# A change to a kernel

A Trainium2 kernel in raw Bass for eight cores. Each change is traced through the code before it is run; then its result is given, and at the end why.

## The inputs

From the reference program:

~~~python
D_MODEL = 1024
BATCH = 8
SEQ = 2048
DEPTH = 1
DEC_BATCH = 128
DEC_SEQ = 8
PAST_LEN = 2048
PAGE_SIZE = 128
HEAD_DIM = 64
H_FOX = 8
H_DIFF = 4
V_DIFF = 2 * HEAD_DIM
W_FOX = H_FOX * HEAD_DIM
W_DIFF_QK = H_DIFF * 2 * HEAD_DIM
W_DIFF_V = H_DIFF * V_DIFF
D_FF = -(-8 * D_MODEL // (3 * 256)) * 256
Q_BLOCK = 128
ALPHA = (2 * DEPTH) ** 0.25
BETA = (8 * DEPTH) ** -0.25
LN_EPS = 1e-5
NEG_INF = -1e30
FORGET_BIAS_INIT = 3.0
COL_SPLITS = (W_FOX, W_FOX, W_FOX, H_FOX, W_DIFF_QK, W_DIFF_QK, W_DIFF_V, D_MODEL, D_MODEL)
D_IN = sum(COL_SPLITS)
def setup_inputs(seed: int = 0) -> dict:
    key = jax.random.key(seed)
    ks = jax.random.split(key, 40)
    n_pages = PAST_LEN // PAGE_SIZE
    n_used = DEC_BATCH * n_pages
    n_phys = (5 * n_used) // 4
    def nrm(k, shape, scale=1.0):
        return jax.random.normal(k, shape, jnp.float32) * scale
    page_table = jax.random.permutation(ks[0], n_phys)[:n_used].reshape(DEC_BATCH, n_pages).astype(jnp.int32)
    return {
        "x_prompt": nrm(ks[1], (BATCH, SEQ, D_MODEL)),
        "x_sample": nrm(ks[2], (DEC_BATCH, DEC_SEQ, D_MODEL)),
        "c_prompt": nrm(ks[3], (BATCH, D_MODEL)),
        "c_sample": nrm(ks[4], (DEC_BATCH, D_MODEL)),
        "cache_k_fox": nrm(ks[5], (DEPTH, n_phys, PAGE_SIZE, H_FOX, HEAD_DIM)),
        "cache_v_fox": nrm(ks[6], (DEPTH, n_phys, PAGE_SIZE, H_FOX, HEAD_DIM)),
        "cache_logf_fox": jax.nn.log_sigmoid(FORGET_BIAS_INIT + nrm(ks[7], (DEPTH, n_phys, PAGE_SIZE, H_FOX))),
        "cache_k_diff": nrm(ks[8], (DEPTH, n_phys, PAGE_SIZE, H_DIFF, 2, HEAD_DIM)),
        "cache_v_diff": nrm(ks[9], (DEPTH, n_phys, PAGE_SIZE, H_DIFF, V_DIFF)),
        "page_table": page_table,
        "w_ada": nrm(ks[10], (DEPTH, D_MODEL, 6 * D_MODEL), 0.5 * D_MODEL ** -0.5),
        "b_ada": nrm(ks[11], (DEPTH, 6 * D_MODEL), 0.01),
        "w_in": nrm(ks[12], (DEPTH, D_MODEL, D_IN), D_MODEL ** -0.5),
        "b_forget": FORGET_BIAS_INIT + nrm(ks[13], (DEPTH, H_FOX), 0.1),
        "lambda_q1": nrm(ks[14], (DEPTH, HEAD_DIM), 0.1),
        "lambda_k1": nrm(ks[15], (DEPTH, HEAD_DIM), 0.1),
        "lambda_q2": nrm(ks[16], (DEPTH, HEAD_DIM), 0.1),
        "lambda_k2": nrm(ks[17], (DEPTH, HEAD_DIM), 0.1),
        "subln_gain": 1.0 + nrm(ks[18], (DEPTH, V_DIFF), 0.02),
        "w_branch_a": nrm(ks[19], (DEPTH, W_FOX, D_MODEL), BETA * W_FOX ** -0.5),
        "w_branch_b": nrm(ks[20], (DEPTH, W_DIFF_V, D_MODEL), BETA * W_DIFF_V ** -0.5),
        "w_out": nrm(ks[21], (DEPTH, D_MODEL, D_MODEL), BETA * D_MODEL ** -0.5),
        "ln1_gain": 1.0 + nrm(ks[22], (DEPTH, D_MODEL), 0.02),
        "ln1_bias": nrm(ks[23], (DEPTH, D_MODEL), 0.02),
        "w_ffn_gate": nrm(ks[24], (DEPTH, D_MODEL, D_FF), BETA * D_MODEL ** -0.5),
        "w_ffn_up": nrm(ks[25], (DEPTH, D_MODEL, D_FF), BETA * D_MODEL ** -0.5),
        "w_ffn_down": nrm(ks[26], (DEPTH, D_FF, D_MODEL), BETA * D_FF ** -0.5),
        "ln2_gain": 1.0 + nrm(ks[27], (DEPTH, D_MODEL), 0.02),
        "ln2_bias": nrm(ks[28], (DEPTH, D_MODEL), 0.02),
    }
~~~

## The kernel

This version passes the check below. Parts that the changes do not touch are left out, as marked.

~~~python
from contextlib import ExitStack
import numpy as np
import concourse.bass as bass
import concourse.mybir as mybir
from concourse.bass_utils import run_bass_kernel_spmd
F32 = mybir.dt.float32
BF16 = mybir.dt.bfloat16
I32 = mybir.dt.int32
AF = mybir.ActivationFunctionType
ALU = mybir.AluOpType
AX = mybir.AxisListType
NCORES = 8
D = 1024
KC = 8
T = 2048
DFF = 2816
FC = 22
DIN = 5128
NR = 17
ALPHA = 2.0 ** 0.25
LN_EPS = 1e-5
# ... lines 22 to 26 left out
NW, NP = 5, 7
LAG = 3
# ... lines 29 to 68 stand in the diff
        self.sem = nc.alloc_semaphore(name)
        self.n = 0
        self.at = {}
        self.last = None
    def up(self, *event, by=1):
        self.n += by
        self.at[event] = self.n
        self.last = event
        return self.sem, by
    def alias(self, *event):
        self.at[event] = self.n
# ... lines 80 to 89 left out
    def wait_ge(self, count, *event):
        value = count.at[event]
        if value > self.passed.get(count, 0):
            self.passed[count] = value
            self.eng.wait_ge(count.sem, value)
# ... lines 95 to 110 left out
        self.scalar_tensor_tensor, self.reciprocal, self.reduce_sum = eng.scalar_tensor_tensor, eng.reciprocal, eng.reduce_sum
# ... lines 112 to 116 left out
def build_program(n_phys):
    nc = bass.Bass("TRN2", target_bir_lowering=False)
    def din(name, shape, dt=F32):
        return nc.dram_tensor(name, list(shape), dt, kind="ExternalInput").ap()
    def dout(name, shape, dt=F32):
        return nc.dram_tensor(name, list(shape), dt, kind="ExternalOutput").ap()
# ... lines 123 to 133 left out
    w_fg = din("w_fg", [D, DFF]); w_fu = din("w_fu", [D, DFF]); w_fd = din("w_fd", [DFF, D])
# ... lines 135 to 140 left out
    mod = nc.dram_tensor("mod", [NR, 4 * D], F32, kind="Internal").ap()
    zkeep = nc.dram_tensor("zkeep", [T, D], F32, kind="Internal").ap()
# ... lines 143 to 160 stand in the diff
            return [("ABs", n - 131)]
# ... lines 162 to 170 stand in the diff
            te = e + 1e-3 * (k + 1)
            WUSE += [(te, te, x) for x in item_blocks(n)]
# ... lines 173 to 175 left out
            elif n < 128:
# ... lines 177 to 181 left out
    ORDER = []
    for n, (use, free, x) in enumerate(WUSE):
        ORDER.append((max(use - WLEAD, WUSE[n - NW][1] if n >= NW else -1e6), 0, x))
    for n, (use, x) in enumerate(PUSE):
        ORDER.append((max(use - PLEAD, ss_at[(n - NP) // 4] if n >= NP else -1e6), 1, ("keys", n)))
        ORDER.append((max(pv_at[n // 4] - PLEAD, pv_at[(n - NP) // 4] if n >= NP else -1e6), 1, ("vals", n)))
    for x in range(11):
        ORDER.append((pv_at[63] + 1 if x < 7 else tail_at[135] + 1, 2, ("WD", x)))
    ORDER.sort(key=lambda o: o[0])
    ORDER = [o[2] for o in ORDER]
    WPLACE = {}
    for x in ORDER:
        if x[0] not in ("keys", "vals", "WD"):
            WPLACE[x] = len(WPLACE)
    WLIST = list(WPLACE)
# ... lines 197 to 199 left out
    for ph in (P1F, P1D):
        for nm, b in ph:
# ... lines 202 to 209 left out
            if nm[0] == "V":
                for t in [] if s else range(16):
                    STAGE[(base, t)] = len(STAGE)
                if s or ph is P1F:
                    STAGE[(base, S)] = len(STAGE)
    STAGED = list(STAGE)
    GATED = [(f, c) for p in range(4) for c in range(4) for f in (2 * p, 2 * p + 1)]
    SWILIST = [(hf, f, c) for hf in range(2) for f in range(FC) for c in (2 * hf, 2 * hf + 1) + ((S,) if hf else ())]
# ... lines 218 to 224 stand in the diff
            return es.enter_context(nc.sbuf_tensor(name, list(shape), dt))
        ident_f = sb("ident_f", [128, 128]); ident_b = sb("ident_b", [128, 128], BF16)
# ... lines 227 to 233 left out
        small = sb("small", [128, 48]); stat = sb("stat", [128, 32]); bnst = sb("bnst", [128, 12])
# ... lines 235 to 259 left out
        mrow = [r1d[0:NR, 3072 + i * 256:3328 + i * 256] for i in range(2)]
# ... lines 261 to 285 left out
        oAB = r4[:, 6144:8192].rearrange("p (j d) -> p j d", d=512)
# ... lines 287 to 308 left out
        filled = Count(nc, "psum_filled")
        by_act = Count(nc, "written_by_act"); by_dve = Count(nc, "written_by_dve"); by_pool = Count(nc, "written_by_pool")
# ... lines 311 to 332 left out
        def pe_program(pe):
            held, turn, ring_now = {}, {"g": 0, "s": 0, "o": 0}, ["g"]
            def fill(ring, freed, *key):
                b = RINGS[ring][turn[ring] % len(RINGS[ring])]
                turn[ring] += 1
                if b in held:
                    pe.wait_ge(held[b][0], *held[b][1])
                held[b] = (freed, key)
                bank[key] = b
                return psum[b]
# ... lines 343 to 351 left out
            def w256(*x):
                return weights(*x)[:, :].rearrange("p (k n) -> p k n", n=256)
            def w512(*x):
                return weights(*x)[:, :].rearrange("p (k n) -> p k n", n=512)
            def accumulate(out, pairs):
                for i, (l, r) in enumerate(pairs):
                    ins = pe.matmul(out, lhsT=l, rhs=r, start=(i == 0), stop=(i == len(pairs) - 1))
                return ins
            def done(*x):
                filled.alias("done", *x)
            def score(u):
# ... lines 363 to 365 left out
                for j in range(4):
                    s = pslot(4 * u + j)
                    pe.wait_ge(k_got[s], 4 * u + j)
                    for blk in range(8):
# ... lines 370 to 377 stand in the diff
                pe.matmul(p_[:, 0:1], lhsT=accS[:, :], rhs=ones_f[:, 0:1], start=True, stop=True).then_inc(*filled.up("acc", b))
# ... lines 379 to 382 left out
            def values(u):
                b, pg = u // 4, u % 4
# ... lines 385 to 392 left out
                filled.alias("pv", u)
                if pg == 3:
                    pe.wait_ge(by_dve, "PTnew", 7)
# ... lines 396 to 401 stand in the diff
                if n == 1:
                    pe.wait_ge(by_dve, "oAs")
                    p_ = fill("g", by_act, "oTs")
# ... lines 405 to 407 left out
                if 2 <= n < 6:
                    w = w256("ABs", n - 2)
                    pe.wait_ge(by_act, "oTs")
                    p_ = fill("g", by_dve, "br", S, n - 2)
                    for q in range(2):
                        for br in range(2):
                            c0 = (2 * q + br) * 128
                            ins = accumulate(p_[:, c0:c0 + 128], [(w[:, 4 * br + k, q * 128:(q + 1) * 128], oTs[:, 4 * br + k, :]) for k in range(4)])
                    ins.then_inc(*filled.up("br", S, n - 2))
                    done("ABs", n - 2)
                if n == 6:
                    pe.wait_ge(by_dve, "mTs", 3)
                    for h in range(2):
                        ws = [w512("WOs", 2 * h + i) for i in range(2)]
                        p_ = fill("g", by_dve, "out", S, h)
                        accumulate(p_[:, :], [(mTs[:, k, :], ws[k // 4][:, k % 4, :]) for k in range(8)]).then_inc(*filled.up("out", S, h))
                        done("WOs", 2 * h)
                        done("WOs", 2 * h + 1)
                if n == 7:
                    back(S)
            def items(ph, i):
                for n in AT.get((ph, i), ()):
                    if n < 128 and even(n):
                        score(n // 2)
# ... lines 432 to 438 stand in the diff
            pe.wait_ge(by_dve, "cT")
            p_ = fill("g", by_dve, "modT")
            for b in (4, 5, 6, 7, 0, 1, 2, 3):
                w = w256("ada", b)
# ... lines 443 to 445 left out
                ins.then_inc(*filled.up("ada", b))
                done("ada", b)
            filled.alias("modT")
            def project(ph, i):
# ... lines 450 to 466 left out
                else:
                    ws = [w512(nm, x) for x in range(2)]
# ... lines 469 to 512 left out
            def attend(X):
                nm = "AB"[X]
                V = Vf if X == 0 else Vd
# ... lines 516 to 525 left out
                for i in range(len(PAIRS) + LAG):
                    if i < len(PAIRS):
                        c, p, kb = PAIRS[i]
# ... lines 529 to 541 left out
                    c, p, kb = PAIRS[i]
                    j0, last = max(0, kb - 4 * c), 4 * c + 3
                    if kb == 0:
                        for x in range(2 if X == 0 else 3):
                            o_[x] = fill("o", by_dve, "o", X, c, p, x)
                        pe.wait_ge(by_dve, "V" + nm, 4 * c + 3)
# ... lines 548 to 551 left out
                    for x in range(2):
                        for j in range(j0, 4):
                            if X == 0:
                                out, first, end = o_[x][:, j * 65:(j + 1) * 65], j == 0, j == 3
                            elif j < 3:
# ... lines 557 to 559 left out
                            ins = pe.matmul(out, lhsT=PT[i % NPT][:, x, j * 128:(j + 1) * 128], rhs=V[:, kb, 2 * p + x if X == 0 else p, :],
                                            start=kb == 0 and first, stop=kb == last and end, skip_group_check=True)
# ... lines 562 to 571 stand in the diff
            def rows(b):
                w = w256("ada", b)
                p_ = single(by_dve, "rows", b)
                accumulate(p_[0:NR, 0:256], [(cT[:, k, :], w[:, k, :]) for k in range(KC)]).then_inc(*filled.up("rows", b))
                done("ada", b)
            def branch(i):
                p, c = i // 4, i % 4
                ga, gb, ab = w256("GA", p), w256("GB", p), w256("AB", p)
                for f in (2 * p, 2 * p + 1):
                    q = slice((f % 2) * 128, (f % 2 + 1) * 128)
                    t = slice(c * 512, (c + 1) * 512)
                    for br, w in ((0, ga), (1, gb)):
                        p_ = fill("g", by_act, "gate", f, c, br)
                        accumulate(p_[:, :], [(w[:, k, q], hT[:, k, t]) for k in range(KC)]).then_inc(*filled.up("gate", f, c, br))
# ... lines 586 to 606 left out
            def outproj(t):
                for h in range(2):
                    ws = [w512("WO", 2 * h + i) for i in range(2)]
                    if h == 0:
                        pe.wait_ge(by_dve, "m", 7, t // 4)
                    p_ = fill("g", by_dve, "out", t, h)
                    accumulate(p_[:, :], [(mT[:, k, t * 128:(t + 1) * 128], ws[k // 4][:, k % 4, :]) for k in range(8)]).then_inc(*filled.up("out", t, h))
                if t == 15:
# ... lines 615 to 629 stand in the diff
                        if h == 0:
                            pe.wait_ge(wd_got, "all")
                            pe.wait_ge(by_dve, "a", FC - 1, S if t == S else t // 4)
                        p_ = fill("g", by_dve, "down", t, h)
                        accumulate(p_[:, :], [((aTs[:, f, :] if t == S else aT(f)[:, (t % 8) * 128:(t % 8 + 1) * 128]), wd[:, f, h * 512:(h + 1) * 512])
# ... lines 635 to 659 left out
        def act_program(act):
# ... lines 661 to 669 left out
            def items(ph, i):
                for n in AT.get((ph, i), ()):
                    u = n // 2
                    if n < 128 and even(n):
                        act.wait_ge(by_dve, "sadd", u)
                        if u >= 2:
                            act.wait_ge(filled, "pv", u - 2)
                            act.wait_ge(by_dve, "psum", u - 2)
                        act.activation(out=PTs[u % 2], in_=tmpS[u % 2].rearrange("p (j c) -> p j c", c=128), func=AF.Exp).then_inc(*by_act.up("sexp", u))
                    elif (n < 128 and u % 4 == 0 and u) or n == 128:
                        b = u // 4 - 1
                        act.wait_ge(filled, "sel", b)
                        if b:
                            act.wait_ge(o_got, b - 1)
                        act.copy(out=osel, in_=ps("sel", b)[0:16, :]).then_inc(*by_act.up("sel", b))
                    elif n == 130:
                        act.wait_ge(filled, "oTs")
                        act.copy(out=oTs, in_=ps("oTs")[:, :].bitcast(BF16).rearrange("p (k t) -> p k t", t=128)).then_inc(*by_act.up("oTs"))
                    elif n == 135:
                        normal(S, zs)
                    elif n == 136:
# ... lines 691 to 697 stand in the diff
                act.wait_ge(by_dve, "ln1", t)
                act.activation(out=z, in_=z, func=AF.Identity, scale=stat[:, s0 + 2:s0 + 3], bias=stat[:, s0 + 3:s0 + 4]).then_inc(*by_act.up("zn", t))
# ... lines 700 to 703 left out
            def h_by_features(c):
                for k in range(0, KC, 2):
                    i = c * 8 + k
                    act.wait_ge(x_got[i % NX], c, k)
                    act.activation(out=hT[:, k, c * 512:(c + 1) * 512], in_=xin[i % NX], func=AF.Identity, bias=modT[:, SH1 + k, 0:1],
                                   scale=modT[:, SC1 + k, 0:1]).then_inc(*by_act.up("hT", c, k))
# ... lines 710 to 741 left out
                                     in_=ps("bias", hf, q)[:, :].rearrange("p (q b g) -> p q b g", b=8, g=16)).then_inc(*by_act.up("bias", hf, q))
# ... lines 743 to 746 left out
            def attend(X):
                for i in range(len(PAIRS) + LAG):
                    if i < len(PAIRS):
                        c, p, kb = PAIRS[i]
# ... lines 751 to 754 left out
                        if X == 0:
                            for x in range(2):
                                act.activation(out=PT[i % NPT][:, x, j0 * 128:512], in_=ps("e", X, i, x)[:, 0:(4 - j0) * 128], func=AF.Exp,
                                               bias=biasF[:, c, kb, 2 * p + x:2 * p + x + 1], scale=1.0).then_inc(*by_act.up("e", X, i, x))
                        else:
                            b = bank.get(("e", X, i, 0), 4)
                            act.activation(out=PT[i % NPT][:, :, j0 * 128:512],
                                           in_=psall[:, b * 512:(b + 2) * 512].rearrange("p (x q) -> p x q", q=512)[:, :, 0:(4 - j0) * 128], func=AF.Exp,
                                           bias=biasD[:, c, kb, p:p + 1], scale=1.0).then_inc(*by_act.up("e", X, i, 1))
                            by_act.alias("e", X, i, 0)
# ... lines 765 to 775 stand in the diff
                    act.copy(out=QT[:, 4 * X + k, c * 512:(c + 1) * 512], in_=ps("oT", X, c, k)[:, :].bitcast(BF16)[:, 0:512]).then_inc(
                        *by_act.up("oT", X, c, k))
            def branch(i):
                p, c = i // 4, i % 4
                for f in (2 * p, 2 * p + 1):
                    u = 2 * (i // 4 * 4 + c) + f % 2
                    for br in range(2):
# ... lines 783 to 785 left out
                        act.activation(out=gate[u % 2][br], in_=ps("gate", f, c, br)[:, :], func=AF.Tanh, scale=0.5).then_inc(*by_act.up("gate", f, c, br))
# ... lines 787 to 806 left out
                    act.activation(out=sg[u % 2][:, 0:n], in_=ps("gu", f, c, 0)[:, 0:n], func=AF.Silu).then_inc(*by_act.up("gu", f, c, 0))
# ... lines 808 to 840 left out
        def dve_program(dve):
            def own():
                dve.wait_ge(by_dve, *by_dve.last)
            v3 = lambda ap: ap.rearrange("p (s q) -> p s q", q=8)
            hq = lambda ap: ap.rearrange("p j (h q) -> p j h q", q=8)
            def items(ph, i):
                for n in AT.get((ph, i), ()):
                    u = n // 2
                    b, pg = u // 4, u % 4
                    if n < 128 and even(n):
                        tv = tmpS[u % 2].rearrange("p (j c) -> p j c", c=128)
                        sv = ps("sadd", u)[:, :].rearrange("p (j c) -> p j c", c=128)
                        dve.wait_ge(filled, "ss", u)
                        if u == 0:
                            own()
                            dve.wait_ge(by_act, "bias", 1, 1)
                        if u >= 2:
                            dve.wait_ge(by_act, "sexp", u - 2)
                        dve.tensor_tensor(out=hq(tv[:, :, 0:64]), in0=hq(sv[:, :, 0:64]),
                                          in1=biasAll[:, :, b, pg * 4:pg * 4 + 4].rearrange("p h g -> p g h").unsqueeze(3).to_broadcast([128, 4, 8, 8]), op=ALU.add)
# ... lines 861 to 868 stand in the diff
                        if pg == 0:
                            if b:
                                dve.wait_ge(filled, "acc", b - 1)
                            dve.reduce_sum(out=accS[:, :], in_=by_key, axis=AX.X).then_inc(*by_dve.up("psum", u))
                        else:
                            own()
                            dve.reduce_sum(out=pgsum[:, :], in_=by_key, axis=AX.X).then_inc(*by_dve.up("pgsum", u))
                            own()
                            dve.tensor_tensor(out=accS[:, :], in0=accS[:, :], in1=pgsum[:, :], op=ALU.add).then_inc(*by_dve.up("psum", u))
                        if pg == 3:
# ... lines 879 to 886 stand in the diff
                dve.wait_ge(filled, "acc", b)
                own()
                dve.reciprocal(out=small[:, 40:41], in_=ps("rl", b)[:, 0:1]).then_inc(*by_dve.up("rl", b))
                own()
                if b:
                    dve.wait_ge(filled, "sel", b - 1)
                dve.scalar_tensor_tensor(out=om, in0=psum[1][:, :], scalar=small[:, 40:41], in1=maskrow[:, :], op0=ALU.mult, op1=ALU.mult).then_inc(
                    *by_dve.up("om", b))
            def tail(n):
# ... lines 896 to 913 left out
                if n == 1:
                    dve.wait_ge(bcs_got, "sc2")
                    dve.scalar_tensor_tensor(out=Gs, in0=sc2s, scalar=1.0, in1=Gs, op0=ALU.add, op1=ALU.mult).then_inc(*by_dve.up("Gs0"))
                    dve.scalar_tensor_tensor(out=Bs, in0=sc2s, scalar=1.0, in1=Bs, op0=ALU.add, op1=ALU.mult).then_inc(*by_dve.up("Bs0"))
                    dve.tensor_scalar_mul(out=g1s, in0=g1s, scalar1=0.5).then_inc(*by_dve.up("g1s"))
                    own()
                    dve.tensor_tensor(out=Bs, in0=Bs, in1=sh2s, op=ALU.add).then_inc(*by_dve.up("GBs"))
                if 2 <= n < 6:
# ... lines 922 to 926 left out
                    dve.scalar_tensor_tensor(out=htmps[:, 0:512].rearrange("p (x t) -> p x t", t=128), in0=gts[:, 4 * p:4 * p + 4, :], scalar=1.0,
                                             in1=ps("br", S, p)[:, :].rearrange("p (x t) -> p x t", t=128), op0=ALU.add, op1=ALU.mult).then_inc(
                        *by_dve.up("br", S, p))
                    own()
                    dve.tensor_tensor(out=mTs[:, 2 * p:2 * p + 2, :], in0=br[:, :, 0, :], in1=br[:, :, 1, :], op=ALU.add).then_inc(*by_dve.up("mTs", p))
                if n == 6:
                    dve.wait_ge(xs2_got, "xs")
                    residual(S, zs, ltmps, g1s)
                    affine(S, zs, htmps, h2bs, Gs, Bs)
            def rsqrt(x, y, a, *event):
                own()
                dve.tensor_scalar(out=y.bitcast(I32), in0=x.bitcast(I32), scalar1=1, scalar2=None, op0=ALU.logical_shift_right).then_inc(*by_dve.up("half", *event))
                own()
                dve.tensor_scalar(out=y.bitcast(I32), in0=y.bitcast(I32), scalar1=-1.0, scalar2=float(0x5f3759df), op0=ALU.mult, op1=ALU.add)
                dve.tensor_scalar_mul(out=x, in0=x, scalar1=-0.5).then_inc(*by_dve.up("guess", *event))
                for i in range(3):
                    own()
                    dve.tensor_tensor(out=a, in0=y, in1=y, op=ALU.mult).then_inc(*by_dve.up("yy", i, *event))
                    own()
                    dve.tensor_tensor(out=a, in0=a, in1=x, op=ALU.mult).then_inc(*by_dve.up("xyy", i, *event))
                    own()
                    dve.scalar_tensor_tensor(out=y, in0=a, scalar=1.5, in1=y, op0=ALU.add, op1=ALU.mult).then_inc(*by_dve.up("newton", i, *event))
            def moments(z, s0, *event):
                for h in range(2):
                    ins = dve.bn_stats(out=bnst[:, h * 6:(h + 1) * 6], in_=z[:, h * 512:(h + 1) * 512])
                ins.then_inc(*by_dve.up("bn", *event))
                own()
                dve.bn_aggr(out=stat[:, s0:s0 + 2], in_=bnst[:, :]).then_inc(*by_dve.up("mean", *event))
# ... lines 955 to 962 stand in the diff
                    dve.scalar_tensor_tensor(out=stat[:, s0 + 3:s0 + 4], in0=stat[:, s0:s0 + 1], scalar=-1.0, in1=stat[:, s0 + 2:s0 + 3], op0=ALU.mult,
                                             op1=ALU.mult).then_inc(*by_dve.up(*event))
                    if t != S and t >= 2:
                        dve.wait_ge(filled, "h2T", t - 2)
                dve.scalar_tensor_tensor(out=out, in0=tmp, scalar=stat[:, s0 + 2:s0 + 3], in1=B_, op0=ALU.mult, op1=ALU.add).then_inc(*by_dve.up(written, *event[1:]))
            def residual(t, z, tmp, g1):
                for h in range(2):
# ... lines 970 to 974 left out
                    dve.scalar_tensor_tensor(out=z[:, n], in0=z[:, n], scalar=ALPHA, in1=tmp[h], op0=ALU.mult, op1=ALU.add).then_inc(*by_dve.up("z1", t, h))
# ... lines 976 to 1087 left out
            def attend(X):
# ... lines 1089 to 1106 left out
                def finish_diff(c, p):
                    rs = small[:, 24:32].rearrange("p (x j) -> p x j", j=4)
                    main = [ps("o", X, c, p, x)[:, 0:387].rearrange("p (j d) -> p j d", d=129) for x in range(2)]
                    ends = ps("o", X, c, p, 2)[:, 0:258].rearrange("p (x d) -> p x d", d=129)
                    dve.reciprocal(out=rs[:, 0, 0:3], in_=main[0][:, :, 128])
                    dve.reciprocal(out=rs[:, 1, 0:3], in_=main[1][:, :, 128])
                    dve.reciprocal(out=rs[:, :, 3], in_=ends[:, :, 128]).then_inc(*by_dve.up("rs", X, c, p))
# ... lines 1114 to 1116 left out
                    dve.tensor_scalar_mul(out=dd[:, 3, :], in0=ends[:, 0, 0:128], scalar1=rs[:, 0, 3:4])
                    dve.tensor_scalar_mul(out=rs[:, 1, :], in0=rs[:, 1, :], scalar1=lamc[:, 0:1]).then_inc(*by_dve.up("rl", X, c, p))
                    own()
                    for j in range(4):
                        ins = dve.scalar_tensor_tensor(out=dd[:, j, :], in0=main[1][:, j, 0:128] if j < 3 else ends[:, 1, 0:128], scalar=rs[:, 1, j:j + 1],
# ... lines 1122 to 1136 stand in the diff
                        dve.wait_ge(filled, "oT", X, c - 1, 3)
# ... lines 1138 to 1143 stand in the diff
                        if kb >= 4 * c:
                            j0 = kb - 4 * c
                            t = PT[i % NPT][:, :, j0 * 128:(j0 + 1) * 128]
                            dve.wait_ge(by_act, "e", X, i, 1)
                            dve.tensor_tensor(out=t, in0=t, in1=tri_b[:, :].unsqueeze(1).to_broadcast([128, 2, 128]), op=ALU.mult).then_inc(*by_dve.up("cut", X, i))
# ... lines 1149 to 1168 stand in the diff
                    dve.wait_ge(filled, "oT", X, c, k)
                    dve.tensor_copy(out=QT[:, 4 * X + k, c * 512:(c + 1) * 512], in_=ps("oT", X, c, k)[:, :].bitcast(BF16)[:, 0:512]).then_inc(
                        *by_dve.up("oT", X, c, k))
            def rows(b):
                dve.wait_ge(filled, "rows", b)
                dve.wait_ge(ba_got[b % 2], b)
                if b >= 10:
                    dve.wait_ge(mod_out[b % 2], b - 2)
                dve.tensor_tensor(out=mrow[b % 2], in0=ps("rows", b)[0:NR, 0:256], in1=badab[b % 2], op=ALU.add).then_inc(*by_dve.up("rows", b))
# ... lines 1178 to 1197 left out
                    dve.tensor_tensor(out=out, in0=ps("gu", f, c, 1)[:, 0:n], in1=sg[u % 2][:, 0:n], op=ALU.mult).then_inc(*by_dve.up("a", f, c))
# ... lines 1199 to 1318 left out
        def pool_program(pool):
# ... lines 1320 to 1348 left out
            def rows(w, r0, nr, c0, ncols):
                return w[r0:r0 + nr, c0:c0 + ncols].rearrange("(k p) n -> p k n", p=128)
            def gather(out, table, index):
                return pool.indirect_dma_start(out=out, out_offset=None, in_=table, in_offset=bass.IndirectOffsetOnAxis(ap=index, axis=0))
            for x in ORDER:
# ... lines 1354 to 1376 left out
                got = w_got[s]
                if n >= NW:
                    pool.wait_ge(filled, "done", *WLIST[n - NW])
                to256 = wr[s][:, :].rearrange("p (k n) -> p k n", n=256)
                to512 = wr[s][:, :].rearrange("p (k n) -> p k n", n=512)
                nm = x[0][0:2]
                if nm == "ad":
                    pool.dma_start(out=to256, in_=rows(w_ada, 0, D, x[1] * 256, 256)).then_inc(*got.up(*x, by=16))
                    if x[1] == 3:
                        with nc.allow_non_contiguous_dma(reason="eight columns of a row"):
                            pool.dma_start(out=wfa, in_=rows(w_in, 0, D, COL["FA"], 8)).then_inc(*wfa_got.up("wfa", by=16))
                elif nm in ("VA", "VB"):
                    pool.dma_start(out=to512, in_=rows(w_in, x[1] * 512, 512, COL[nm], 512)).then_inc(*got.up(*x, by=16))
                elif nm in COL:
                    pool.dma_start(out=to256, in_=rows(w_in, 0, D, COL[nm] + x[1] * 256, 256)).then_inc(*got.up(*x, by=16))
                elif nm == "AB":
                    pool.dma_start(out=to256[:, 0:4, :], in_=rows(w_ba, 0, 512, x[1] * 256, 256)).then_inc(*got.up(*x, by=16))
                    pool.dma_start(out=to256[:, 4:8, :], in_=rows(w_bb, 0, 512, x[1] * 256, 256)).then_inc(*got.up(*x, by=16))
# ... lines 1395 to 1402 stand in the diff
                        if hf:
                            pool.wait_ge(by_dve, "scan", 0)
                        gather(Lst, clf, ptT[:, hf:hf + 1]).then_inc(*lg_got.up(hf, by=16))
        def sp_program(sp):
# ... lines 1407 to 1410 left out
            def items(ph, i):
                for n in AT.get((ph, i), ()):
                    u = n // 2
                    if (n < 128 and n % 2 and u % 4 == 0 and u) or n == 128:
                        b = u // 4 - 1
                        sp.wait_ge(by_act, "sel", b)
                        sp.dma_start(out=oS[8 * b:8 * b + 8, 0:512], in_=osel[0:8, :]).then_inc(*o_got.up(b, 0, by=16))
                        sp.dma_start(out=oS[8 * b:8 * b + 8, 512:1024], in_=osel[8:16, :]).then_inc(*o_got.up(b, by=16))
                    if n == 129:
                        for t in range(12, 16):
                            sp.wait_ge(z_out[t % 4], t)
                        sp.wait_ge(by_dve, "h2", 15)
                        sp.dma_start(out=sc2s, in_=by_token(SC2)).then_inc(*bcs_got.up("sc2", by=16))
                        for dst, src in ((Gs, every_row(ln1g)), (Bs, every_row(ln1b)), (g1s, by_token(G1)), (sh2s, by_token(SH2))):
                            sp.dma_start(out=dst, in_=src).then_inc(*bcs_got.up("sc2", by=16))
                        for x in range(12, 16):
                            sp.wait_ge(g_out[x % 4], x)
                        sp.dma_start(out=gts, in_=gkeep.rearrange("f p t -> p f t")).then_inc(*g_back.up("all", by=16))
                    if n == 130:
                        sp.wait_ge(by_dve, "oAs")
                        sp.dma_start(out=zs, in_=xs_in).then_inc(*xs2_got.up("xs", by=16))
# ... lines 1432 to 1474 left out
            for i in range(len(P1F)):
# ... lines 1476 to 1491 stand in the diff
                    for f in (i // 4 * 2, i // 4 * 2 + 1):
# ... lines 1493 to 1498 left out
            for b in (22, 23):
                sp.wait_ge(mod_out[b % 2], b)
# ... lines 1501 to 1599 left out
~~~

## The check

Each version is built for the chip and then run in the instruction-level simulator with its race detector on. The run must end, and the outputs must be finite and agree with the reference within bounds. A version can fail by a data race, a semaphore race, a deadlock, NaN or inf, wrong values, a read of memory that it has not written, or a refusal by the build. The simulator fills memory that was never written with NaN and refuses most reads of bytes that still belong to an earlier tile.

## Change 1, to the kernel above

~~~diff
--- before.py
+++ after.py
@@ -29,40 +29,37 @@
 NPT = 4
 NX = 16
 S = "S"
+PAIRS = [(c, p, kb) for c in range(4) for p in range(4) for kb in range(4 * c + 4)]
+STEP = {i: n for n, i in enumerate(i for i, (c, p, kb) in enumerate(PAIRS) if kb % 4 == 2)}
 P1F = [("QA", 0), ("QA", 1), ("QBs", 0), ("QBs", 1), ("KBs", 0), ("KBs", 1), ("VBs", 0), ("KA", 0), ("KA", 1), ("VA", 0)]
 P1D = [("QB", 0), ("QB", 1), ("KB", 0), ("KB", 1), ("VB", 0)]
-LENGTHS = ([("1f", i, {"Q": 15, "K": 15, "V": 20}[n[0]] if n[-1] != "s" else 1.5) for i, (n, _) in enumerate(P1F)]
-           + [("2f", i, 1.3 * (4 * (i // 4) + 4)) for i in range(16)]
-           + [("1d", i, 15) for i in range(5)]
-           + [("2d", i, 1.3 * (4 * (i // 4) + 4)) for i in range(16)]
-           + [("3", i, 14) for i in range(16)]
-           + [("4", i, 11) for i in range(16)]
-           + [("F0", i, 8) for i in range(22)])
+LENGTHS = ([("1f", i, {"Q": 16, "K": 16, "V": 20}[n[0]] if n[-1] != "s" else 2, 0.6) for i, (n, _) in enumerate(P1F)]
+           + [("2f", i, 5.5, 0.8) for i in range(40)]
+           + [("1d", i, 15, 0.6) for i in range(5)]
+           + [("2d", i, 5, 1.0) for i in range(40)]
+           + [("3", i, 14, 0.9) for i in range(16)]
+           + [("4", i, 10, 0.5) for i in range(16)]
+           + [("F0", i, 8, 0.7) for i in range(22)])
 FIRST_ITEM, LAST_ITEM = ("1f", 7), ("F0", 11)
-N_ITEMS = 137
+ITEMS = [0] + [n for u in range(1, 64) for n in (2 * u, 2 * u - 1)] + [127] + list(range(128, 137))
 def make_plan():
-    t, at = 0.0, {}
-    ends = {}
-    for ph, i, dt in LENGTHS:
+    t, done, at, ends, share = 0.0, 0.0, {}, {}, {}
+    for ph, i, dt, w in LENGTHS:
         t += dt
+        done += w * dt
         ends[(ph, i)] = t
-    t0, t1 = ends[FIRST_ITEM], ends[LAST_ITEM]
+        share[(ph, i)] = done
+    t0, t1 = share[FIRST_ITEM], share[LAST_ITEM]
     n = 0
-    for ph, i, dt in LENGTHS:
-        e = ends[(ph, i)]
+    for ph, i, dt, w in LENGTHS:
+        e = share[(ph, i)]
         while n < 129 and e >= t0 + (t1 - t0) * n / 128:
-            at.setdefault((ph, i), []).append(n)
+            at.setdefault((ph, i), []).append(ITEMS[n])
             n += 1
-        if e > t1:
-            if n < N_ITEMS:
-                at.setdefault((ph, i), []).append(n)
-                n += 1
-            if ph == "F0" and i >= 20 and n < N_ITEMS:
-                at.setdefault((ph, i), []).append(n)
-                n += 1
-    while n < N_ITEMS:
-        at.setdefault(("F0", 21), []).append(n)
-        n += 1
+        if e > t1 and n < len(ITEMS):
+            at.setdefault((ph, i), []).append(ITEMS[n])
+            n += 1
+    assert n == len(ITEMS)
     return at, ends
 class Count:
     def __init__(self, nc, name):
@@ -143,18 +140,19 @@
     gkeep = nc.dram_tensor("gkeep", [16, 128, 128], F32, kind="Internal").ap()
     AT, ENDS = make_plan()
     WLEAD, PLEAD = 50.0, 26.0
+    TURN = (3, 5)
     def blocks_of(ph, i):
         if ph == "1f" or ph == "1d":
             nm, b = (P1F if ph == "1f" else P1D)[i]
             return [(nm, 0), (nm, 1)] if nm[0] == "V" else [(nm, b)]
         if ph == "2f":
-            return [("ada", i + 8)]
+            return [("ada", 8 + 4 * c + p) for n, (c, p, kb) in enumerate(PAIRS) if STEP.get(n) == i and kb == 4 * c + 2]
         if ph == "3":
             return [("GA", i // 4), ("GB", i // 4), ("AB", i // 4)] if i % 4 == 0 else []
         if ph == "4":
             return [("WO", n) for n in range(4)] if i == 0 else []
         if ph in ("F0", "F1"):
-            return [("GU", int(ph[1]), i)]
+            return [("FG", int(ph[1]), i // 2), ("FU", int(ph[1]), i // 2)] if i % 2 == 0 else []
         return []
     def item_blocks(n):
         if 131 <= n < 135:
@@ -162,9 +160,9 @@
         return [("WOs", x) for x in range(4)] if n == 135 else []
     WUSE = [(-100.0 + n, -99.0 + n, ("ada", b)) for n, b in enumerate((4, 5, 6, 7, 0, 1, 2, 3))]
     PUSE, pv_at, ss_at, tail_at = [], {}, {}, {}
-    for ph, i, dt in LENGTHS + [("F1", i, 8) for i in range(22)]:
+    for ph, i, dt, _ in LENGTHS + [("F1", i, 8, 0) for i in range(22)]:
         e = ENDS.get((ph, i), ENDS[("F0", 21)] + 100 + 8 * i)
-        held = dt * (4 if ph == "3" else 16 if ph == "4" else 1)
+        held = dt * (4 if ph == "3" else 16 if ph == "4" else 2 if ph[0] == "F" else 1)
         if ph != "2f":
             WUSE += [(e - dt, e - dt + held, x) for x in blocks_of(ph, i)]
         for k, n in enumerate(AT.get((ph, i), ())):
@@ -218,7 +216,6 @@
     SWIGLU = {x: n for n, x in enumerate(SWILIST)}
     ZTILES = list(range(16)) + [S]
     ZTURN = {t: n for n, t in enumerate(ZTILES)}
-    PAIRS = [(c, p, kb) for c in range(4) for p in range(4) for kb in range(4 * c + 4)]
     es = ExitStack()
     with es:
         def sb(name, shape, dt=F32):
@@ -370,8 +367,6 @@
                         ins = pe.matmul(p_[:, j * 128 + blk * 16:j * 128 + blk * 16 + 16], lhsT=kpage[s][:, blk * 128:(blk + 1) * 128],
                                         rhs=QBD[:, blk, u // 4, :], start=True, stop=True)
                 ins.then_inc(*filled.up("ss", u))
-                if u and u % 4 == 0:
-                    sums(u // 4 - 1)
             def sums(b):
                 pe.wait_ge(by_dve, "psum", 4 * b + 3)
                 p_ = single(by_dve, "rl", b)
@@ -396,6 +391,7 @@
                     pe.wait_ge(by_dve, "VA", S)
                     pe.matmul(psum[1][0:64, :], lhsT=PTnew[:, b, 0:64], rhs=Vs[:, 0:512], start=False, stop=True)
                     pe.matmul(psum[1][64:128, :], lhsT=PTnew[:, b, 64:128], rhs=Vs[:, 512:1024], start=False, stop=True).then_inc(*filled.up("last", b))
+                    sums(b)
                 if pg == 0 and b:
                     select(b - 1)
             def tail(n):
@@ -432,7 +428,6 @@
                     elif n < 128:
                         values(n // 2)
                     elif n == 128:
-                        sums(15)
                         select(15)
                     else:
                         tail(n - 129)
@@ -562,10 +557,11 @@
                     ins.then_inc(*filled.up("v", X, i))
                     if kb == last:
                         filled.alias("o", X, c, p)
-                        items("2f" if X == 0 else "2d", c * 4 + p)
                         if X == 0:
                             rows(8 + c * 4 + p)
-                    if c and p == 0 and kb == 3:
+                    if i in STEP:
+                        items("2f" if X == 0 else "2d", STEP[i])
+                    if c and p == 0 and kb == TURN[X]:
                         turned(c - 1)
                 turned(3)
                 ring_now[0] = "g"
@@ -615,15 +611,17 @@
                     for x in range(4):
                         done("WO", x)
             def gate_up(hf, f):
-                w = w256("GU", hf, f)
+                ws, q = (w256("FG", hf, f // 2), w256("FU", hf, f // 2)), slice((f % 2) * 128, (f % 2 + 1) * 128)
                 for c in (2 * hf, 2 * hf + 1) + ((S,) if hf else ()):
                     h, n = (oTs, 128) if c == S else (QT[:, :, c * 512:(c + 1) * 512], 512)
                     if f == 0:
                         pe.wait_ge(by_act, "h2T", S if c == S else 4 * c + 3)
                     for x in range(2):
                         p_ = fill("g", (by_act, by_dve)[x], "gu", f, c, x)
-                        accumulate(p_[:, 0:n], [(w[:, k, x * 128:(x + 1) * 128], h[:, k, :]) for k in range(KC)]).then_inc(*filled.up("gu", f, c, x))
-                done("GU", hf, f)
+                        accumulate(p_[:, 0:n], [(ws[x][:, k, q], h[:, k, :]) for k in range(KC)]).then_inc(*filled.up("gu", f, c, x))
+                if f % 2:
+                    done("FG", hf, f // 2)
+                    done("FU", hf, f // 2)
             def down(hf):
                 for t in list(range(8 * hf, 8 * hf + 8)) + ([S] if hf else []):
                     for h in range(2):
@@ -691,7 +689,9 @@
                         features(S)
             def deviation(s0, *event):
                 act.wait_ge(by_dve, "mean", *event)
-                act.activation(out=stat[:, s0 + 2:s0 + 3], in_=stat[:, s0 + 1:s0 + 2], func=AF.Sqrt, bias=LN_EPS, scale=1.0).then_inc(*by_act.up("std", *event))
+                act.activation(out=stat[:, s0 + 2:s0 + 3], in_=stat[:, s0 + 1:s0 + 2], func=AF.Ln, bias=LN_EPS, scale=1.0).then_inc(*by_act.up("ln_var", *event))
+                act.wait_ge(by_act, "ln_var", *event)
+                act.activation(out=stat[:, s0 + 2:s0 + 3], in_=stat[:, s0 + 2:s0 + 3], func=AF.Exp, scale=-0.5).then_inc(*by_act.up("rstd", *event))
             def normal(t, z):
                 s0 = 16 if t == S else 4 * (t % 2)
                 deviation(s0, "ln1", t)
@@ -765,11 +765,20 @@
                     if i < LAG:
                         continue
                     c, p, kb = PAIRS[i - LAG]
-                    if kb == 4 * c + 3:
-                        items("2f" if X == 0 else "2d", c * 4 + p)
-                    if c and p == 0 and kb == 3:
+                    if i - LAG in STEP:
+                        items("2f" if X == 0 else "2d", STEP[i - LAG])
+                    if X and kb == 3 and i > LAG + 3:
+                        inverse_rms(*PAIRS[i - LAG - 4][0:2])
+                    if c and p == 0 and kb == TURN[X]:
                         turned(X, c - 1)
+                if X:
+                    inverse_rms(3, 3)
                 turned(X, 3)
+            def inverse_rms(c, p):
+                act.wait_ge(by_dve, "ss", c, p)
+                act.activation(out=small[:, 36:40], in_=small[:, 32:36], func=AF.Ln, bias=LN_EPS, scale=1.0 / 128).then_inc(*by_act.up("ln_ms", c, p))
+                act.wait_ge(by_act, "ln_ms", c, p)
+                act.activation(out=small[:, 36:40], in_=small[:, 36:40], func=AF.Exp, scale=-0.5).then_inc(*by_act.up("rms", c, p))
             def turned(X, c):
                 for k in (0, 2):
                     act.wait_ge(filled, "oT", X, c, k)
@@ -861,8 +870,6 @@
                         dve.tensor_tensor(out=hq(tv[:, :, 64:128]), in0=hq(sv[:, :, 64:128]),
                                           in1=alibS[:, pg * 4:pg * 4 + 4, :].unsqueeze(3).to_broadcast([128, 4, 8, 8]), op=ALU.add).then_inc(
                             *by_dve.up("sadd", u))
-                        if u and pg == 0:
-                            normalize(b - 1)
                     elif n < 128:
                         by_key = PTs[u % 2].rearrange("p j c -> p c j")
                         dve.wait_ge(by_act, "sexp", u)
@@ -879,8 +886,7 @@
                             dve.wait_ge(by_dve, "PTnew", 7)
                             own()
                             dve.tensor_tensor(out=accS[:, :], in0=accS[:, :], in1=PTnew[:, b, :], op=ALU.add).then_inc(*by_dve.up("psum", u))
-                    elif n == 128:
-                        normalize(15)
+                            normalize(b)
                     elif n >= 129:
                         tail(n - 129)
             def normalize(b):
@@ -955,8 +961,7 @@
             def scaled(s0, z, tmp, out, G, B_, read, written, *event):
                 own()
                 dve.scalar_tensor_tensor(out=tmp, in0=z, scalar=stat[:, s0:s0 + 1], in1=G, op0=ALU.subtract, op1=ALU.mult).then_inc(*by_dve.up(read, *event[1:]))
-                dve.wait_ge(by_act, "std", *event)
-                dve.reciprocal(out=stat[:, s0 + 2:s0 + 3], in_=stat[:, s0 + 2:s0 + 3]).then_inc(*by_dve.up("rstd", *event))
+                dve.wait_ge(by_act, "rstd", *event)
                 own()
                 if event[0] == "ln1":
                     t = event[1]
@@ -1122,15 +1127,13 @@
                                                        in1=dd[:, j, :], op0=ALU.mult, op1=ALU.add)
                         if j >= 2:
                             ins.then_inc(*by_dve.up("o", X, c, p, j - 1))
+                def squares(c, p):
                     own()
                     dve.tensor_tensor(out=dsq, in0=dd, in1=dd, op=ALU.mult).then_inc(*by_dve.up("sq", c, p))
                     own()
-                    ss = small[:, 32:36]
-                    dve.reduce_sum(out=ss, in_=dsq, axis=AX.X).then_inc(*by_dve.up("ss", c, p))
-                    own()
-                    dve.tensor_scalar(out=ss, in0=ss, scalar1=1.0 / 128, scalar2=LN_EPS, op0=ALU.mult, op1=ALU.add).then_inc(*by_dve.up("ms", c, p))
-                    own()
-                    rsqrt(ss, small[:, 36:40], small[:, 44:48], c, p)
+                    dve.reduce_sum(out=small[:, 32:36], in_=dsq, axis=AX.X).then_inc(*by_dve.up("ss", c, p))
+                def root_mean_square(c, p):
+                    dve.wait_ge(by_act, "rms", c, p)
                     own()
                     dve.tensor_tensor(out=dd, in0=dd, in1=small[:, 36:40].unsqueeze(2).to_broadcast([128, 4, 128]), op=ALU.mult).then_inc(*by_dve.up("dn", c, p))
                     if p == 0 and c:
@@ -1138,6 +1141,8 @@
                     own()
                     dve.tensor_tensor(out=oAB[:, :, p * 128:(p + 1) * 128], in0=dd, in1=gsub[:, :].unsqueeze(1).to_broadcast([128, 4, 128]), op=ALU.mult).then_inc(
                         *by_dve.up("on", c, p))
+                    if p == 3:
+                        by_dve.alias("oAB", X, c)
                 for i in range(len(PAIRS) + LAG):
                     if i < len(PAIRS):
                         c, p, kb = PAIRS[i]
@@ -1149,20 +1154,27 @@
                     if i < LAG:
                         continue
                     c, p, kb = PAIRS[i - LAG]
+                    if X and kb == 3 and i > LAG + 3:
+                        root_mean_square(*PAIRS[i - LAG - 4][0:2])
                     if kb == 4 * c + 3:
                         dve.wait_ge(filled, "o", X, c, p)
                         own()
                         if X == 0:
                             finish_fox(c, p)
+                            if p == 3:
+                                by_dve.alias("oAB", X, c)
+                            rows(8 + c * 4 + p)
                         else:
                             finish_diff(c, p)
-                        if p == 3:
-                            by_dve.alias("oAB", X, c)
-                        items("2f" if X == 0 else "2d", c * 4 + p)
-                        if X == 0:
-                            rows(8 + c * 4 + p)
-                    if c and p == 0 and kb == 3:
+                    if i - LAG in STEP:
+                        items("2f" if X == 0 else "2d", STEP[i - LAG])
+                    if X and kb == 2 and i > LAG + 2:
+                        squares(*PAIRS[i - LAG - 3][0:2])
+                    if c and p == 0 and kb == TURN[X]:
                         turned(X, c - 1)
+                if X:
+                    squares(3, 3)
+                    root_mean_square(3, 3)
                 turned(X, 3)
             def turned(X, c):
                 for k in (1, 3):
@@ -1395,8 +1407,7 @@
                 elif nm == "WO":
                     pool.dma_start(out=to512, in_=rows(w_out, (x[1] % 2) * 512, 512, (x[1] // 2) * 512, 512)).then_inc(*got.up(*x, by=16))
                 else:
-                    pool.dma_start(out=to256[:, :, 0:128], in_=rows(w_fg, 0, D, x[2] * 128, 128)).then_inc(*got.up(*x, by=16))
-                    pool.dma_start(out=to256[:, :, 128:256], in_=rows(w_fu, 0, D, x[2] * 128, 128)).then_inc(*got.up(*x, by=16))
+                    pool.dma_start(out=to256, in_=rows(w_fg if nm == "FG" else w_fu, 0, D, x[2] * 256, 256)).then_inc(*got.up(*x, by=16))
                 if x == ("QBs", 1):
                     for hf in range(2):
                         pool.wait_ge(by_dve, "made")
@@ -1476,16 +1487,22 @@
                 project("1f", i)
                 items("1f", i)
             sp.wait_ge(by_dve, "PTnew", 7)
-            for i in range(16):
-                b = i + 8
-                items("2f", i)
+            def load_bias(b):
                 sp.dma_start(out=badab[b % 2], in_=every_row(b_ada[0:1, b * 256:(b + 1) * 256], NR)).then_inc(*ba_got[b % 2].up(b, by=16))
-                sp.wait_ge(by_dve, "rows", b)
-                sp.dma_start(out=mod[:, (b - 8) * 256:(b - 7) * 256], in_=mrow[b % 2]).then_inc(*mod_out[b % 2].up(b, by=16))
+            load_bias(8)
+            for i, (c, p, kb) in enumerate(PAIRS):
+                if kb == 4 * c + 3:
+                    b = 8 + 4 * c + p
+                    if b < 23:
+                        load_bias(b + 1)
+                    sp.wait_ge(by_dve, "rows", b)
+                    sp.dma_start(out=mod[:, (b - 8) * 256:(b - 7) * 256], in_=mrow[b % 2]).then_inc(*mod_out[b % 2].up(b, by=16))
+                if i in STEP:
+                    items("2f", STEP[i])
             for i in range(len(P1D)):
                 project("1d", i)
                 items("1d", i)
-            for i in range(16):
+            for i in range(40):
                 items("2d", i)
             for i in range(16):
                 if i % 4 == 3:
~~~

### Trace

1. Hunks, in order.
- Plan: `PAIRS` moves up, `STEP` is new, `LENGTHS` gains weights, `ITEMS` reorders score and value items, and an assert is added.
- Weights: `GU` blocks become `FG`/`FU`, two per pair of f, in the five `wr` slots. `held` becomes `2 * dt` for F phases.
- PE: `sums(b)` moves into `values`, items run at `STEP`, `TURN = (3, 5)`, and `gate_up` releases weights only at odd f.
- ACT: Sqrt becomes Ln+Exp on `stat`; new `inverse_rms` on `small[:, 32:40]`.
- DVE: `normalize` moves, `finish_diff` is split into `squares` and `root_mean_square`, and a reciprocal goes.
- Pool loads 256 columns per FG/FU block. SP gets `load_bias` one ahead and 40 item steps.

2. Plan counts. `ITEMS` has 1 + 126 + 1 + 9 = 137 entries. `STEP` counts kb % 4 == 2, giving c+1 per pair, 4·(1+2+3+4) = 40, which matches both 40-entry phases. Index 128 falls at F0 11, where e equals t1 (or at F0 12 if rounding pushes it). From F0 12, `if e > t1` adds one item per phase: 129 at 12, 130 at 13, 131 at 14, 132 at 15, 133 at 16, 134 at 17, 135 at 18, 136 at 19. Ten phases hold eight items, so the assert holds.

3. Decode reorder. PE runs score(u) and then values(u-1). ACT `sexp` u waits `"pv", u - 2`, which PE issued before score(u). For pg 3, `sums(b)` waits `"psum", 4 * b + 3`, which DVE raises before `normalize(b)` waits `"acc", b`. There is no cycle. For `om`, `psum[1]` is read after `acc`, which follows `last` on PE; the Trainium skill's TensorE page says matmuls complete in program order. `om` is rewritten after `"sel", b - 1`, issued in values(4b), earlier. This closes.

4. Layer norm. `deviation` writes Ln into `stat[s0+2]`, waits `ln_var`, writes Exp with scale -0.5, and raises `rstd`. DVE waits `by_act, "rstd"` and its `own()` covers `tmp`. exp(-0.5·ln(var+eps)) is 1/std, so dropping the reciprocal is right. Closed by the `rstd` wait.

5. RMS split. `squares` of the previous pair runs at kb 2 through `PAIRS[i - LAG - 3]`; `root_mean_square` runs at kb 3 through `PAIRS[i - LAG - 4]`. Both indices name the previous pair's last element; the first pair is excluded and (3,3) follows the loop.
- `dd` is read before `finish_diff` of the same kb 3 step when c = 0.
- ACT writes `small[:, 36:40]` after `ss`, which follows the previous `dn` through `own()`. DVE rewrites 32:36 after waiting the previous `rms`.
- `oAB` of c-1, p 3 is written at kb 3 of (c, 0); `turned(c-1)` comes at kb 5, present for c ≥ 1.
- ACT's `inverse_rms` comes after its exps for step i, whose scores PE issues before the values of i-LAG. No wait runs backwards.

6. SP. `load_bias(b+1)` uses slot (b+1) % 2, last read by rows(b-1), which SP waited for at the previous pair. Closed by `sp.wait_ge(by_dve, "rows", b)`.

7. Weight loads, shape. FG and FU read columns x[2]·256 to +256, x[2] ≤ 10, ending at 2816 = DFF. `q` selects the half by f % 2. The data is right.

8. Weight slots. Pool loads WLIST in order and block n waits `filled, "done", *WLIST[n - NW]` with NW = 5. FGk and FUk are now released only under `if f % 2`. Question: can a tail item fall between an even f and its odd f and need a slot that they hold? Item 135 is at F0 18, which is even, and takes WOs 0 to 3. FG9 and FU9 are then held until gate_up(0, 19).

9. The actual order comes from `max(use - WLEAD, WUSE[n - NW][1])`. Let eK be the end of F0 K. The lead of 50 is just over six F steps, so the second term governs here. With WUSE by use time:
a0 FG7 (free e15), a1 FU7, a2 ABs0 (e14+), a3 FG8 (free e17), a4 FU8, a5 ABs1 (e15+), a6 ABs2 (e16+), a7 FG9 (free e19), a8 FU9, a9 ABs3 (e17+), a10 to a13 WOs 0 to 3, a14 FG10, a15 FU10.
Keys: a0 e9, a1 e11, a2 e11, a3 e13, a4 e13, a5 e15, a6 e15, a7 e14+, a8 e17, a9 e17, a10 e15+, a11 e16+, a12 e19, a13 e19, a14 e17+, a15 e18+.
Sorted positions: 0 FG7, 1 FU7, 2 ABs0, 3 FG8, 4 FU8, 5 FG9, 6 ABs1, 7 ABs2, 8 WOs0, 9 WOs1, 10 FU9, 11 ABs3, 12 FG10, 13 FU10, 14 WOs2, 15 WOs3.

10. Position 10, FU9, waits for `done` of position 5, FG9. FG9 is done only at gate_up(0, 19), and gate_up(0, 18) already needs FU9. Pool also has ABs3 behind FU9, so PE may stop even earlier, at item 134. PE waits for Pool's load and Pool waits for PE's `done`.

11. Lines 177 to 181 are left out, so whether WUSE is sorted before the keys is not seen. Test the appended order instead: FG7, FU7, ABs0, ABs1, FG8, FU8, ABs2, ABs3, FG9, FU9, WOs0 to 3, FG10, FU10. The same keys sort to: FG7, FU7, ABs0, ABs1, FG8, ABs3, FU8, ABs2, FG9, WOs1, FU9, WOs0, WOs2, FU10, WOs3, FG10. FU10 at 13 waits for FG9 at 8, released at gate_up(0, 19). WOs3 is behind FU10 on Pool, and tail item 135 at F0 18 needs WOs3 first. This order also stops.

12. Even with no reordering, FG9, FU9, WOs0 to 3 are six blocks alive before FG9's release against five slots: the load of WOs3 would wait for FG9. The old `done("GU", hf, f)` released each block at its own f, so no block that a `gate_up` had already used was held across an item here. Calling `items` before `gate_up` at f = 18 does not help: in step 10 FU9 still waits on FG9, and in step 11 WOs3 still comes before gate_up(0, 19).

13. Weighing. The decode, norm and RMS changes close. The weight ring does not: holding FG/FU over two f steps makes Pool and PE wait on each other around F0 17 to 18, on every schedule and under both orders tested. The forecast is a deadlock late in the first FFN half.

Verdict before the run: it deadlocks (chance of passing: 5 in 100).

### Result

The version deadlocked.

~~~text
DeadlockException: Deadlock detected!
simulate(): machine quiescent with 5 timeline(s) still parked — deadlock:
  Core 0: PE waits for PL, PL waits for PE.
  Core 0: PE is stuck at I-10623 (EventSemaphore, just before kernel.py:355): weights_in_slot1 (Sem105) is 272 and must be >= 288. PL I-19515 (DMACopy, kernel.py:1408) would add 16, but comes 6 instructions after I-19509, where PL is stuck; 4 more instructions would add to it.
  Core 0: PL is stuck at I-19509 (EventSemaphore, just before kernel.py:1410): psum_filled (Sem100) is 1464 and must be >= 1469. PE I-10631 (Matmult, kernel.py:355) would add 1, but comes 8 instructions after I-10623, where PE is stuck; 179 more instructions would add to it.
  Core 0: SP is stuck at I-19988 (EventSemaphore, just before kernel.py:1541): written_by_dve (Sem102) is 1064 and must be >= 1071. DVE I-17487 (TensorTensor, kernel.py:978) would add 1, but comes 2 instructions after I-17485, where DVE is stuck; 233 more instructions would add to it.
  Core 0: ACT is stuck at I-14588 (EventSemaphore, just before kernel.py:692): written_by_dve (Sem102) is 1064 and must be >= 1068. DVE I-17487 (TensorTensor, kernel.py:978) would add 1, but comes 2 instructions after I-17485, where DVE is stuck; 233 more instructions would add to it.
  Core 0: DVE is stuck at I-17485 (EventSemaphore, just before kernel.py:978): psum_filled (Sem100) is 1464 and must be >= 1465. PE I-10631 (Matmult, kernel.py:355) would add 1, but comes 8 instructions after I-10623, where PE is stuck; 179 more instructions would add to it.
~~~

## Trying a fix

Steps 11 and 12 found it. PL line 1410, at psum_filled 1469, fits FU10 waiting for FG9: `out` S 1 makes 1465, `gate_up(0, 19)` four more. Line 1408, for which PE waits at weights_in_slot1 288, fits WOs3. Item 135 has to run after an odd `gate_up`.

~~~diff
--- before.py
+++ after.py
@@ -57,5 +57,5 @@
             at.setdefault((ph, i), []).append(ITEMS[n])
             n += 1
-        if e > t1 and n < len(ITEMS):
+        if e > t1 + 6 and n < len(ITEMS):
             at.setdefault((ph, i), []).append(ITEMS[n])
             n += 1
~~~

An F0 step adds 5.6 of share, so the tail starts at F0 13: item 135 falls at 19, item 136 at 20, and the assert holds. With step 11's rule, FG10 follows FG9, WOs2 follows WOs0, WOs3 follows FU9, and each is released before it is needed. WOs2 relies on the release of WOs0 after h = 0. The remaining risk is a race or a wrong value in the new norm code that the deadlock hid. Chance of passing: 80 in 100.

The patched version passed the check.

The pass confirms that moving the tail one F0 step later breaks the cycle; the patched version was not run on a chip. It cures the fault and keeps the 256-column loads, but items 129 to 136 all start a step later. "Item 135 has to run after an odd `gate_up`" is too strong: running only its h = 1 half there would also do. That items follow `gate_up` rests on left-out lines. The `ORDER` keys and `item_blocks` are other places where a mend could be tried.

## Why change 1 failed

The rule is in the code: Pool loads weight blocks in one fixed order, and a load into one of the `NW` = 5 slots waits `"done", *WLIST[n - NW]`. Before the change, `done("GU", hf, f)` came at every f, so no F0 block that a `gate_up` had already used stayed held across a tail item; one loaded ahead could. A chip would hang too, because these are real semaphore waits; not run.

The trace in hindsight. The forecast was right, and by the true cause. Step 11 decided it, with its appended order; step 8 had asked the right question.

Steps 9 and 10 are false about the built order. "Position 10, FU9, waits for `done` of position 5, FG9" would stop PE before the tail's output product. The run got past `gate_up(0, 18)` and the first `"out", S` half. "PE may stop even earlier, at item 134" is false likewise; it stopped inside item 135.

Both orders rested on left-out lines 177 to 181; the result rules out the use-sorted one. Step 12 counts the six blocks and five slots correctly, and in that order `WOs` 3 would indeed wait for `FG9`. Its word "alive" is false: `done("WOs", 2 * h)` and the next line release `WOs` 0 and 1 after h = 0, so the six are never all needed at once. Slots are reused by position in the load order, and that is what makes the load wait.

The two-step hold and the five slots do not by themselves make the deadlock: the patched version keeps the two-step hold and the five slots, and passes with the tail one F0 step later.

To carry over. When a change lengthens how long a ring's blocks are held, count the blocks that must be loaded from a block's own load to its release, including those of work interleaved in that span, against the slots and the fixed load order.
